# Start-up path: the first modulation's shift copy, the opening weight splits and the first matmul piece rearranged across ScalarE, VectorE and TensorE

A Trainium2 kernel in raw Bass, reviewed for correctness before it was run.

## The reference

~~~python
import jax, jax.numpy as jnp
from jax import lax
import numpy as np
D_MODEL = 2048
BATCH = 1
SEQ = 256
DEPTH = 1
CHUNK = 64
EPS = 1e-6
POOL_WIDTH = 1024
POOL_WINDOWS = (2, 4, 8, 16)
N_POOL_GROUPS = 4
POOL_GROUP = POOL_WIDTH // N_POOL_GROUPS
N_Q_HEADS = 16
N_KV_HEADS = 4
HEAD_DIM = 64
ATTN_WIDTH = N_Q_HEADS * HEAD_DIM
KV_WIDTH = N_KV_HEADS * HEAD_DIM
WINDOW = 128
WINDOW_CHUNKS = WINDOW // CHUNK
CONV_WIDTH = 1024
CONV_KERNEL = 31
N_BRANCHES = 3
IN_SPLITS = (POOL_WIDTH, POOL_WIDTH, ATTN_WIDTH, KV_WIDTH, KV_WIDTH, ATTN_WIDTH,
             CONV_WIDTH, CONV_WIDTH, CONV_WIDTH, N_BRANCHES * D_MODEL)
IN_WIDTH = 2 * POOL_WIDTH + 2 * ATTN_WIDTH + 2 * KV_WIDTH + 3 * CONV_WIDTH + N_BRANCHES * D_MODEL
kernel_name = "hybrid_pool_swa_conformer_parallel"
def rms_norm(x, g):
    xf = x.astype(jnp.float32)
    y = xf * lax.rsqrt(jnp.mean(xf * xf, axis=-1, keepdims=True) + EPS)
    return y.astype(x.dtype) * g
def layer_norm(x, g, b):
    xf = x.astype(jnp.float32)
    mu = jnp.mean(xf, axis=-1, keepdims=True)
    var = jnp.mean(jnp.square(xf - mu), axis=-1, keepdims=True)
    return ((xf - mu) * lax.rsqrt(var + EPS)).astype(x.dtype) * g + b
def multiscale_pool(u, pool_w, pool_scale):
    B, S, _ = u.shape
    ug = u.astype(jnp.float32).reshape(B, S, N_POOL_GROUPS, POOL_GROUP)
    cs = jnp.cumsum(ug, axis=1)
    t = jnp.arange(S)
    means = []
    for gi, w in enumerate(POOL_WINDOWS):
        c_g = cs[:, :, gi]
        prev = jnp.pad(c_g, ((0, 0), (w, 0), (0, 0)))[:, :S]
        cnt = jnp.minimum(t + 1, w).astype(jnp.float32)[None, :, None]
        means.append((c_g - prev) / cnt)
    mixed = (jnp.stack(means, axis=2) - ug).astype(u.dtype)
    y = jnp.einsum('bsgc,gcd->bsgd', mixed, pool_w)
    return y.reshape(B, S, POOL_WIDTH) * pool_scale
def window_attention(q, k, v, sink):
    B, S = q.shape[:2]
    nc = S // CHUNK
    grp = N_Q_HEADS // N_KV_HEADS
    qc = q.reshape(B, nc, CHUNK, N_KV_HEADS, grp, HEAD_DIM)
    pad = WINDOW_CHUNKS * CHUNK
    def band(t):
        tp = jnp.pad(t, ((0, 0), (pad, 0), (0, 0), (0, 0)))
        tp = tp.reshape(B, nc + WINDOW_CHUNKS, CHUNK, N_KV_HEADS, HEAD_DIM)
        return jnp.concatenate([tp[:, i:i + nc] for i in range(WINDOW_CHUNKS + 1)], axis=2)
    kb, vb = band(k), band(v)
    s = jnp.einsum('bnqhgd,bnkhd->bnhgqk', qc, kb).astype(jnp.float32) * (HEAD_DIM ** -0.5)
    n_keys = (WINDOW_CHUNKS + 1) * CHUNK
    key_chunk = jnp.arange(nc)[:, None] - WINDOW_CHUNKS + jnp.arange(n_keys)[None, :] // CHUNK
    valid = (key_chunk >= 0)[None, :, None, None, None, :]
    s = jnp.where(valid, s, -jnp.inf)
    sk = sink.astype(jnp.float32).reshape(1, 1, N_KV_HEADS, grp, 1, 1)
    m = jnp.maximum(jnp.max(s, axis=-1, keepdims=True), sk)
    p = jnp.exp(s - m)
    denom = jnp.sum(p, axis=-1, keepdims=True) + jnp.exp(sk - m)
    p = (p / denom).astype(v.dtype)
    o = jnp.einsum('bnhgqk,bnkhd->bnqhgd', p, vb)
    return o.reshape(B, S, ATTN_WIDTH)
def conformer_conv(a, b, dw, dw_b, ln_g, ln_b, pw):
    g = a * jax.nn.sigmoid(b)
    gp = jnp.pad(g, ((0, 0), (CONV_KERNEL - 1, 0), (0, 0)))
    y = lax.conv_general_dilated(gp, dw[:, None, :], window_strides=(1,), padding='VALID',
                                 dimension_numbers=('NWC', 'WIO', 'NWC'),
                                 feature_group_count=CONV_WIDTH) + dw_b
    y = jax.nn.silu(layer_norm(y, ln_g, ln_b))
    return y @ pw
def setup_inputs(seed: int = 0) -> dict:
    key = jax.random.key(seed)
    ks = jax.random.split(key, 20)
    f32 = jnp.float32
    def nrm(k, shape, scale):
        return jax.random.normal(k, shape, f32) * scale
    L, D = DEPTH, D_MODEL
    return {
        "x": nrm(ks[0], (BATCH, SEQ, D), 1.0),
        "c": nrm(ks[1], (BATCH, D), 1.0),
        "norm_g": 1.0 + nrm(ks[2], (L, D), 0.05),
        "w_ada": nrm(ks[3], (L, D, 3 * D), 0.5 * D ** -0.5),
        "b_ada": nrm(ks[4], (L, 3 * D), 0.01),
        "w_in": nrm(ks[5], (L, D, IN_WIDTH), D ** -0.5),
        "pool_w": nrm(ks[6], (L, N_POOL_GROUPS, POOL_GROUP, POOL_GROUP), POOL_GROUP ** -0.5),
        "pool_scale": 1.0 + nrm(ks[7], (L, POOL_WIDTH), 0.1),
        "attn_sink": nrm(ks[8], (L, N_Q_HEADS), 1.0),
        "conv_dw": nrm(ks[9], (L, CONV_KERNEL, CONV_WIDTH), CONV_KERNEL ** -0.5),
        "conv_dw_b": nrm(ks[10], (L, CONV_WIDTH), 0.01),
        "conv_ln_g": 1.0 + nrm(ks[11], (L, CONV_WIDTH), 0.05),
        "conv_ln_b": nrm(ks[12], (L, CONV_WIDTH), 0.01),
        "conv_pw": nrm(ks[13], (L, CONV_WIDTH, CONV_WIDTH), CONV_WIDTH ** -0.5),
        "w_branch_pool": nrm(ks[14], (L, POOL_WIDTH, D), POOL_WIDTH ** -0.5),
        "w_branch_attn": nrm(ks[15], (L, ATTN_WIDTH, D), ATTN_WIDTH ** -0.5),
        "w_branch_conv": nrm(ks[16], (L, CONV_WIDTH, D), CONV_WIDTH ** -0.5),
        "w_out": nrm(ks[17], (L, D, D), D ** -0.5),
        "final_g": 1.0 + nrm(ks[18], (D,), 0.05),
    }
def reference(x, c, norm_g, w_ada, b_ada, w_in, pool_w, pool_scale, attn_sink, conv_dw, conv_dw_b,
              conv_ln_g, conv_ln_b, conv_pw, w_branch_pool, w_branch_attn, w_branch_conv, w_out,
              final_g):
    B, S, _ = x.shape
    split_idx = np.cumsum(IN_SPLITS)[:-1].tolist()
    c_act = jax.nn.silu(c)
    for l in range(DEPTH):
        mod = c_act @ w_ada[l] + b_ada[l]
        shift, scale, gate = jnp.split(mod, 3, axis=-1)
        h = rms_norm(x, norm_g[l]) * (1 + scale[:, None]) + shift[:, None]
        proj = h @ w_in[l]
        pool_u, pool_z, q, k, v, attn_z, conv_a, conv_b, conv_z, gates = jnp.split(proj, split_idx, axis=-1)
        y_pool = multiscale_pool(pool_u, pool_w[l], pool_scale[l]) * jax.nn.silu(pool_z)
        y_attn = window_attention(q.reshape(B, S, N_Q_HEADS, HEAD_DIM),
                                  k.reshape(B, S, N_KV_HEADS, HEAD_DIM),
                                  v.reshape(B, S, N_KV_HEADS, HEAD_DIM),
                                  attn_sink[l]) * jax.nn.silu(attn_z)
        y_conv = conformer_conv(conv_a, conv_b, conv_dw[l], conv_dw_b[l], conv_ln_g[l], conv_ln_b[l],
                                conv_pw[l]) * jax.nn.silu(conv_z)
        g_pool, g_attn, g_conv = jnp.split(jax.nn.sigmoid(gates), 3, axis=-1)
        merged = (g_pool * (y_pool @ w_branch_pool[l])
                  + g_attn * (y_attn @ w_branch_attn[l])
                  + g_conv * (y_conv @ w_branch_conv[l]))
        x = x + gate[:, None] * (merged @ w_out[l])
    return rms_norm(x, final_g)
_drawn_inputs = setup_inputs
def setup_inputs(seed=0):
    import zlib
    import numpy as np
    out = dict(_drawn_inputs(seed))
    spreads = {}
    factors = {'norm_g': 6.072,
     'b_ada': 8.0,
     'pool_scale': 5.814,
     'attn_sink': 8.0,
     'conv_dw_b': 64.0,
     'conv_ln_g': 49.522,
     'conv_ln_b': 200.0}
    for name, (base, spread) in spreads.items():
        noise = np.random.default_rng([zlib.crc32(name.encode()), seed]).standard_normal(out[name].shape)
        drawn = base * np.exp(spread * noise) if base else spread * noise
        out[name] = __import__('jax').numpy.asarray(drawn.astype(out[name].dtype))
    for name, factor in factors.items():
        out[name] = (out[name] * factor).astype(out[name].dtype)
    return out
~~~

## The kernel before

This version passed the check below.

Parts that the change does not touch are left out, as marked.

~~~python
import concourse.bass as bass
from concourse import mybir
from contextlib import ExitStack
P = 128
D_MODEL, SEQ = 2048, 256
TH = SEQ // P
KT = D_MODEL // P
COLS = 512
PK = 4
RING = 4
EPS = 1e-6
BRANCH = 1024
BT = BRANCH // P
TAPS = 31
HEADS, KV_HEADS, HEAD_DIM = 16, 4, 64
GROUP = HEADS // KV_HEADS
CHUNK = 64
WINDOWS = (2, 4, 8, 16)
PAD = 16
SLOT = TAPS - 1 + SEQ
COL_POOL_U, COL_POOL_Z, COL_Q, COL_KV, COL_ATTN_Z = 0, 1024, 2048, 3072, 3584
COL_CONV_A, COL_CONV_B, COL_CONV_Z, COL_GATES = 4608, 5632, 6656, 7680
MASKED = -1e30
V_NORM_G, V_B_ADA, V_POOL_SCALE, V_DW_B, V_LN_G, V_LN_B, V_ROWS = 0, 16, 48, 56, 64, 72, 80
CHUNKS = [("a0", 4), ("b0", 4), ("a1", 4), ("b1", 4), ("u0", 4), ("u1", 4), ("zp0", 4), ("zp1", 4),
# ... lines 26 to 30 left out
OPEN = ("a0", "b0", "a1", "b1", "u0", "u1", "zp0")
QUARTERS = 4
WIDTH = len(OPEN)
OPENING = WIDTH * QUARTERS
STAY = 2
NUM, CHUNK_OF, END = {}, {}, {}
_m, _n = 0, 0
for _name, _pieces in CHUNKS:
    for _i in range(_pieces):
        _at = _i * WIDTH + OPEN.index(_name) if _name in OPEN else _m + _i
        CHUNK_OF[_at] = (_name, _i, _pieces)
        END[_name] = _at + 1
# ... lines 43 to 46 left out
M_END = _m
LOADS = [(_kind, 0, _i) for _kind in ("scale", "shift") for _i in range(4)]
for _k in range(QUARTERS):
    for _j in range(WIDTH):
        LOADS += [("weights", WIDTH * _k + _j, 0)]
        if _k + 1 < QUARTERS and 2 <= _j < 6:
            LOADS += [("shift", _k + 1, _j - 2), ("scale", _k + 1, _j - 2)]
GATE_AFTER = (112, 113, 115, 116, 118, 119, 121, 122, 124, 125, 127, 128, 130, 131, 133, 134)
for _m in range(OPENING, M_END):
    LOADS += [("weights", _m, 0)]
    if _m in GATE_AFTER:
        LOADS += [("gate", *divmod(GATE_AFTER.index(_m), 4))]
LOAD_OF = {load: g for g, load in enumerate(LOADS)}
RAWS = 6
SLOT_OF, BEFORE = [], []
_last = {_s: -1 for _s in range(RAWS)}
for _g in range(len(LOADS)):
    _s = _g % RAWS if _g <= LOAD_OF["weights", WIDTH * (QUARTERS - 1), 0] else min(range(RING), key=_last.get)
    SLOT_OF.append(_s)
    BEFORE.append(_last[_s])
    _last[_s] = _g
def load_of(m):
    return LOAD_OF["weights", m, 0]
def by_heads(load):
    return load[0] == "weights" and CHUNK_OF[load[1]][0][:2] == "ba"
def landed(g):
    return sum((32 if by_heads(load) else 16) for s, load in zip(SLOT_OF[:g + 1], LOADS) if s == SLOT_OF[g])
def shifts(g):
    return sum(load[0] == "shift" for load in LOADS[:g + 1])
def raws(g):
    return g + 1 - shifts(g)
HALVED = (1, WIDTH - 1, WIDTH)
TAPS_AT = {m: 4 for m in range(26, 88)}
QUAD = 32
def program(nc, a, out):
    F32 = mybir.dt.float32
    F32R = mybir.dt.float32r
    ALU = mybir.AluOpType
    ACT = mybir.ActivationFunctionType
    AX = mybir.AxisListType.X
    SHARE = 1280
    base = 16512
    KB = 1024
    def at(name, shape, dt, offset):
        return nc.alloc_sbuf_tensor_at(name, shape, dt, offset=base + offset)
    act_h = at("act_h", [P, KT, SEQ], F32R, 0)
    act_l = at("act_l", [P, KT, SEQ], F32R, 16 * KB)
    wh = at("wh", [P, RING, PK, COLS], F32R, 32 * KB)
    wl = at("wl", [P, RING, PK, COLS], F32R, 64 * KB)
    raw = [at(f"raw{s}", [P, PK, COLS], F32, offset * KB) for s, offset in enumerate((96, 104, 112, 120, 128, 184))]
    square_out = at("square_out", [P, D_MODEL], F32, 144 * KB)
    h_tmp = at("h_tmp", [P, PK, SEQ], F32, 136 * KB)
    x_chan = at("x_chan", [P, KT, SEQ], F32, 144 * KB)
    x_tok = at("x_tok", [P, TH, D_MODEL], F32, 160 * KB)
    ada_sums = at("ada_sums", [P, COLS], F32, 176 * KB)
    shift_rows = at("shift_rows", [P, COLS], F32, 178 * KB)
    c_wide = at("c_wide", [P, KT, QUAD], F32, 180 * KB)
    part = {name: at(f"part_{name}", [P, TH, COLS], F32, offset * KB)
            for name, offset in (("a1", 192), ("b1", 196), ("u0", 160), ("u1", 164), ("zp0", 140))}
# ... lines 106 to 171 left out
    with ctx:
        def bank(name, shape):
            return ctx.enter_context(nc.psum_tensor(name, shape, F32))
        def sem(name):
            return ctx.enter_context(nc.semaphore(name))
# ... lines 177 to 238 left out
        SOURCE = {"a0": (w_in, COL_CONV_A), "a1": (w_in, COL_CONV_A + COLS), "b0": (w_in, COL_CONV_B),
# ... lines 240 to 256 left out
        PARTS = WIDTH - STAY
# ... lines 258 to 264 left out
        UNITS = 2 * KV_HEADS
        PAIRS = GROUP // 2
# ... lines 267 to 275 left out
        def _(sp):
            sp.dma_start(c_in, a["c"][0].rearrange("(p k) -> p k", k=KT)).then_inc(c_loaded, 16)
            for g, (kind, q, i) in enumerate(LOADS):
# ... lines 279 to 282 left out
                if before >= 0 and LOADS[before][0] == "shift":
                    sp.wait_ge(shift_done, shifts(before))
                elif before >= 0:
                    sp.wait_ge(raw_done, raws(before))
# ... lines 287 to 306 left out
            for h in range(TH):
                for n in range(2):
                    cols = slice(SHARE // 2 * n, SHARE // 2 * (n + 1))
                    sp.wait_ge(out_ready, 2 * h + n + 1)
                    sp.dma_start(out_rows[:, h, cols], x_res[:, h, cols]).then_inc(stored, 16)
            sp.wait_ge(stored, 16 * 3 * TH)
        @block.gpsimd
        def _(pool):
# ... lines 315 to 328 left out
            nc.gpsimd.iota(inv_count[:, 3, :], pattern=[[1, PAD]], base=1, channel_multiplier=0,
                           allow_small_or_imprecise_dtypes=True).then_inc(counts_ready, 1)
            nc.gpsimd.memset(ones[:, :], 1.0)
            chained(nc.gpsimd.memset(mask[:, :], 0.0))
            nc.gpsimd.memset(mask[0:CHUNK, CHUNK:P], MASKED)
            nc.gpsimd.memset(mask[0:CHUNK, P + 3 * CHUNK:P + 4 * CHUNK], MASKED)
            nc.gpsimd.memset(mask[CHUNK:P, P:P + CHUNK], MASKED).then_inc(consts_ready, 1)
            pool.wait_ge(h_ready, KT)
            pool.dma_start(sinks, a["attn_sink"][0, :].partition_broadcast(P)).then_inc(sink_loaded, 16)
            pool.dma_start(pool_w[:, :, :, :], a["pool_w"][0].rearrange("g (k p) n -> p g k n", p=P)
# ... lines 339 to 348 left out
        def _(act):
            def split(m):
                if m < M_END:
                    g = load_of(m)
                    if m == WIDTH - 1:
                        act.wait_ge(first_loaded, 32)
                    else:
                        act.wait_ge(loaded[SLOT_OF[g]], landed(g))
                    if m >= RING:
                        act.wait_ge(used, m - RING + 1)
                    if m >= M_END - RING:
                        act.wait_ge(weights_gated, m - M_END + RING + 1)
                    low, rest = slice(0, PK // 2), slice(PK // 2, PK)
                    if m in HALVED:
                        nc.scalar.activation(wh[:, m % RING, low, :], raw[SLOT_OF[g]][:, low, :], ACT.Copy
                                             ).then_inc(half_high, 1)
                        act.wait_ge(loaded[SLOT_OF[g]], landed(g))
                        nc.scalar.activation(wh[:, m % RING, rest, :], raw[SLOT_OF[g]][:, rest, :], ACT.Copy
                                             ).then_inc(high_done, 1)
                        return
                    nc.scalar.activation(wh[:, m % RING], raw[SLOT_OF[g]][:, :, :], ACT.Copy).then_inc(high_done, 1)
            def evacuate(name, dst, func):
                act.wait_ge(used, END[name])
                nc.scalar.activation(dst, sums_of(name)[:, :, :], func).then_inc(acc_free[NUM[name] % 2], 1)
            def spread(dst, src, ready, count, signal):
                act.wait_ge(ready, count)
                nc.scalar.activation(dst, src, ACT.Copy).then_inc(signal, 1)
            def by_tiles(bank_):
                return bank_[:, :].rearrange("p (t s) -> p t s", t=4)
            act.wait_ge(c_loaded, 16)
            nc.scalar.activation(c_act, c_in, ACT.Silu).then_inc(c_ready, 1)
            for h in range(TH):
                act.wait_ge(x_loaded[h], 16)
                if h:
                    act.wait_ge(x_squared, h)
                nc.scalar.activation(square_out[:, :], x_tok[:, h, :], ACT.Square,
                                     accum_out=x_sum[:, h:h + 1]).then_inc(x_squared, 1)
            act.wait_ge(var_ready, 1)
            nc.scalar.activation(x_rstd, x_var, ACT.Sqrt).then_inc(root_ready, 1)
            for b in range(4):
                spread(x_chan[:, 4 * b:4 * b + 4, :], x_side(b), x_t, b + 1, x_copied)
            def copy_shift(q):
                spread(shift_rows[:, :], pb[:, 0:COLS], shift_done, 4 * (q + 1), shift_copied)
            def first_split_tile(t):
                act.wait_ge(first_loaded, 16)
                nc.scalar.activation(wh[:, 0, t, :], raw[SLOT_OF[load_of(0)]][:, t, :], ACT.Copy).then_inc(first_high, 1)
            def first_split_rest():
                g = load_of(0)
                tiles = slice(PK // 2, PK)
                act.wait_ge(loaded[SLOT_OF[g]], landed(g))
                nc.scalar.activation(wh[:, 0, tiles, :], raw[SLOT_OF[g]][:, tiles, :], ACT.Copy).then_inc(high_done, 1)
            def modulate_tile(t):
                act.wait_ge(first_products, 1)
                act.wait_ge(mod_ready, 1)
                nc.scalar.activation(act_h[:, t, :], h_tmp[:, t, :], ACT.Identity, bias=mod_shift[:, t:t + 1]
                                     ).then_inc(h_high, 1)
            def modulate_second():
                act.wait_ge(mod_ready, 2)
                act.wait_ge(h_ready, PK)
                for t in range(PK):
                    last = nc.scalar.activation(act_h[:, PK + t, :], x_chan[:, PK + t, :], ACT.Identity,
                                                scale=mod_scale[:, t:t + 1], bias=mod_shift[:, t:t + 1])
                last.then_inc(h_high, PK)
            def modulate(q):
                act.wait_ge(mod_ready, q + 1)
                act.wait_ge(h_ready, PK * q)
                for t in range(PK):
                    last = nc.scalar.activation(h_tmp[:, t, :], x_chan[:, PK * q + t, :], ACT.Identity,
                                                scale=mod_scale[:, t:t + 1], bias=mod_shift[:, t:t + 1])
                last.then_inc(h_full, 1)
                act.wait_ge(h_full, q - 1)
                nc.scalar.activation(act_h[:, PK * q:PK * q + PK, :], h_tmp[:, :, :], ACT.Copy).then_inc(h_high, PK)
            def keep(m):
                act.wait_ge(used, m + 1)
                for h in range(TH):
                    nc.scalar.activation(part[CHUNK_OF[m][0]][:, h, :], part_banks[part_turn(m, h) % 3], ACT.Copy
                                         ).then_inc(part_copied, 1)
            copy_shift(0)
            first_split_tile(0)
            first_split_tile(1)
            modulate_tile(0)
            modulate_tile(1)
            first_split_rest()
            modulate_tile(2)
            modulate_tile(3)
            for k in range(QUARTERS - 1):
                m = WIDTH * k
                split(m + 1)
                split(m + 2)
                if k == 1:
                    keep(m - 1)
                split(m + 3)
                split(m + 4)
                if k == 0:
                    keep(m + 2)
                    keep(m + 3)
                split(m + 5)
                if k == 0:
                    keep(m + 4)
                copy_shift(k + 1)
                split(m + 6)
                if k == 0:
                    keep(m + 5)
                if k == 0:
                    modulate_second()
                split(m + 7)
                if k:
                    modulate(k + 1)
            def softmax_exp(u):
                width = P * (u % 2 + 1)
                act.wait_ge(max_ready, u + 1)
                for g in range(GROUP):
                    cols = slice(g * width, (g + 1) * width)
                    nc.scalar.activation(probs[:, cols], probs[:, cols], ACT.Exp, bias=neg_max[:, g:g + 1],
                                         accum_out=denom[:, g:g + 1])
                nc.scalar.activation(sink_exp, sink_exp, ACT.Exp).then_inc(exp_done, 1)
            def copy_probs(u):
                width = COLS * (u % 2 + 1)
                act.wait_ge(probs_td, u + 1)
                nc.scalar.activation(probs_t[:, :, :].rearrange("p k c -> p (k c)")[:, 0:width],
                                     pb[:, 0:width], ACT.Copy).then_inc(probs_copied, 1)
            def take_heads(name, dst, func):
                act.wait_ge(used, END[name])
# ... lines 472 to 485 left out
            def square_result(j, h, ready):
                act.wait_ge(res_ready, ready)
                if j or h:
                    act.wait_ge(res_squared, TH * j + h)
                res = out_tmp[:, h, :] if j == 3 else x_res[:, h, bass.ts(j, COLS)]
                nc.scalar.activation(square_dump, res, ACT.Square,
                                     accum_out=out_sums[:, 4 * h + j:4 * h + j + 1]).then_inc(res_squared, 1)
            for m in range(OPENING - WIDTH - RING + 1, M_END):
                if m == 22:
                    evacuate("b0", glu_b[:, :, :], ACT.Sigmoid)
# ... lines 496 to 498 left out
                if m == 24:
                    act.wait_ge(pads_ready, 1)
                    spread(conv_slots[:, 2:6, TAPS - 1:SLOT], by_tiles(pb), glu_t, 1, glu_copied)
                if m == 27:
                    spread(conv_slots[:, 6:10, TAPS - 1:SLOT], by_tiles(pa), glu_t, 2, glu_copied)
                if m == 28:
                    act.wait_ge(part_done, 5)
                    nc.scalar.activation(pool_silu[0][:, :, :], part["zp0"][:, :, :], ACT.Silu).then_inc(part_silu, 1)
                    spread(pool_in[:, 0:4, PAD:PAD + SEQ], by_tiles(pb), u_t, 1, u_copied)
                if m == 30:
                    spread(pool_in[:, 4:8, PAD:PAD + SEQ], by_tiles(pa), u_t, 2, u_copied)
                if m == 31:
                    evacuate("zp1", pool_silu[1][:, :, :], ACT.Silu)
                if m in (35, 37):
                    b = (m - 35) // 2
                    act.wait_ge(y_t, 1 + b)
                    for t in range(4):
                        k = 4 * b + t
                        last = nc.scalar.activation(y_h[:, k, :], (pb, pa)[b][:, bass.ts(t, SEQ)], ACT.Copy,
                                                    scale=vec[:, V_POOL_SCALE + k:V_POOL_SCALE + k + 1])
                    last.then_inc(y_high, 1)
                if m == 59:
                    take_heads("za0", z_tok, ACT.Silu)
                if m == 61:
                    spread(zs_attn[:, 0:4, :], by_tiles(pa), z_t, 1, z_copied)
                if m == 63:
                    evacuate("kv", kv_tok[:, :, :], ACT.Copy)
# ... lines 526 to 608 left out
        def _(dve):
# ... lines 610 to 614 left out
            def split(m):
                if m in HALVED:
                    low, rest = slice(0, PK // 2), slice(PK // 2, PK)
                    dve.wait_ge(half_high, HALVED.index(m) + 1)
                    nc.vector.tensor_tensor(wl[:, m % RING, low, :], raw[SLOT_OF[load_of(m)]][:, low, :],
                                            wh[:, m % RING, low, :].bitcast(F32), ALU.subtract).then_inc(half_low, 1)
                    dve.wait_ge(high_done, m + 1)
                    nc.vector.tensor_tensor(wl[:, m % RING, rest, :], raw[SLOT_OF[load_of(m)]][:, rest, :],
                                            wh[:, m % RING, rest, :].bitcast(F32), ALU.subtract).then_inc(raw_done, 1)
                elif m < M_END:
                    dve.wait_ge(high_done, m + 1)
                    nc.vector.tensor_tensor(wl[:, m % RING], raw[SLOT_OF[load_of(m)]][:, :, :],
                                            wh[:, m % RING].bitcast(F32), ALU.subtract).then_inc(raw_done, 1)
                    if M_END - RING <= m + 2 < M_END:
                        gate_weights(m + 2)
# ... lines 630 to 670 left out
            def first_split_rest():
                tiles = slice(PK // 2, PK)
                dve.wait_ge(high_done, 1)
                nc.vector.tensor_tensor(wl[:, 0, tiles, :], raw[SLOT_OF[load_of(0)]][:, tiles, :],
                                        wh[:, 0, tiles, :].bitcast(F32), ALU.subtract).then_inc(raw_done, 1)
            def first_split_tile(t):
                dve.wait_ge(first_high, t + 1)
                nc.vector.tensor_tensor(wl[:, 0, t, :], raw[SLOT_OF[load_of(0)]][:, t, :], wh[:, 0, t, :].bitcast(F32),
                                        ALU.subtract).then_inc(first_low, 1)
            def modulation_columns(q):
                k = PK * q
                dve.wait_ge(mod_t, q + 1)
                if q:
                    dve.wait_ge(h_high, PK * q)
                    scale_part(q)
                groups = pb[:, 0:COLS].rearrange("p (t g r) -> p t g r", t=PK, g=PK)[:, :, :, 0]
                chained(nc.vector.tensor_reduce(mod_shift, groups, AX, ALU.add))
                nc.vector.tensor_tensor(mod_shift, mod_shift, vec[:, V_B_ADA + k:V_B_ADA + k + 4], ALU.add
# ... lines 689 to 699 left out
            def hidden_tile(t):
                dve.wait_ge(first_products, 1)
                dve.wait_ge(mod_ready, 1)
                dve.wait_ge(h_high, t + 1)
                nc.vector.scalar_tensor_tensor(act_l[:, t, :], h_tmp[:, t, :], mod_shift[:, t:t + 1],
                                               act_h[:, t, :].bitcast(F32), ALU.add, ALU.subtract).then_inc(h_ready, 1)
            def hidden_full():
                dve.wait_ge(mod_ready, 2)
                dve.wait_ge(h_ready, PK)
                for t in range(PK):
                    last = nc.vector.tensor_scalar(h_tmp[:, t, :], x_chan[:, PK + t, :], mod_scale[:, t:t + 1],
                                                   mod_shift[:, t:t + 1], ALU.mult, ALU.add)
                chained(last)
            def hidden_low(q):
                dve.wait_ge(h_high, PK * (q + 1))
                nc.vector.tensor_tensor(act_l[:, PK * q:PK * q + PK, :], h_tmp[:, :, :],
                                        act_h[:, PK * q:PK * q + PK, :].bitcast(F32), ALU.subtract).then_inc(h_ready, PK)
            def add_part(m):
                total = part[CHUNK_OF[m][0]]
# ... lines 719 to 723 left out
            def last_part(name):
                total = part[name][:, :, :]
                dve.wait_ge(used, END[name])
                dve.wait_ge(part_added, 4 * PARTS)
                ins = nc.vector.tensor_tensor(total, sums_of(name)[:, :, :], total, ALU.add)
                if name in NUM:
                    ins.then_inc(acc_free[NUM[name] % 2], 1)
                    dve.wait_ge(*freed(name))
                    nc.vector.engine_nop().then_inc(part_done, 1)
                else:
                    ins.then_inc(part_done, 1)
            dve.wait_ge(c_ready, 1)
            nc.vector.tensor_copy(c_wide[:, :, :], c_act.unsqueeze(2).broadcast_to([P, KT, QUAD])).then_inc(c_spread, 1)
            scale_piece(0, 0)
            dve.wait_ge(x_squared, 2)
            nc.vector.tensor_scalar(x_var, x_sum, 1.0 / D_MODEL, EPS, ALU.mult, ALU.add).then_inc(var_ready, 1)
            dve.wait_ge(var_ready, 1)
            inverse_root(x_rstd, x_var, newton, 1)
            for h in range(TH):
                last = nc.vector.tensor_scalar(x_tok[:, h, :], x_tok[:, h, :], x_rstd[:, h:h + 1], None, ALU.mult)
            last.then_inc(x_scaled, 1)
            scale_piece(0, 1)
            scale_piece(0, 2)
            scale_piece(0, 3)
            vectors()
            dve.wait_ge(first_scale_t, 1)
            chained(scale_part(0))
            first_scaled()
            first_split_tile(0)
            modulation_columns(0)
            first_split_tile(1)
            hidden_tile(0)
            hidden_tile(1)
            first_split_rest()
            hidden_tile(2)
            hidden_tile(3)
            def window_counts():
                dve.wait_ge(counts_ready, 1)
                for g in range(4):
                    chained(nc.vector.tensor_scalar(inv_count[:, g, :], inv_count[:, 3, :], float(WINDOWS[g]), None,
                                                    ALU.min))
                chained(nc.vector.reciprocal(inv_count[:, :, :], inv_count[:, :, :]))
            for k in range(QUARTERS - 1):
                m = WIDTH * k
                split(m + 1)
                split(m + 2)
                if k == 2:
                    add_part(m - 1)
                scale_piece(k + 1, 0)
                if k == 0:
                    window_counts()
                split(m + 3)
                scale_piece(k + 1, 1)
                if k:
                    add_part(m + 2)
                split(m + 4)
# ... lines 780 to 790 left out
                if k:
                    split(m + 7)
                    hidden_low(k + 1)
                else:
                    hidden_full()
                    hidden_low(k + 1)
                    split(m + 7)
            def conv_tap(i):
# ... lines 799 to 804 left out
                window, tap = conv_slots[:, t + 2, k:k + SEQ], taps[:, TAPS * t + k:TAPS * t + k + 1]
                sums = conv_slots[:, t, 0:SEQ]
                if k == 0:
                    if pair:
                        dve.wait_ge(conv_dve, i - 1)
                    ins = nc.vector.tensor_scalar(sums, window, tap, vec[:, V_DW_B + t:V_DW_B + t + 1],
                                                  ALU.mult, ALU.add)
                else:
                    dve.wait_ge(conv_dve, i - 1)
                    ins = nc.vector.scalar_tensor_tensor(sums, window, tap, sums, ALU.mult, ALU.add)
                ins.then_inc(conv_dve, 1)
            def pool_windows(i):
                dve.wait_ge(u_copied, i + 1)
                for g in (2 * i, 2 * i + 1):
# ... lines 819 to 827 left out
                    chained(nc.vector.tensor_tensor(early, early,
                                                    inv_count[:, g:g + 1, :].broadcast_to([P, 2, PAD]), ALU.mult))
                    tokens = u[:, :, PAD:2 * PAD]
                    nc.vector.tensor_tensor(tokens, early, tokens, ALU.subtract)
                    tokens = u[:, :, 2 * PAD:PAD + SEQ]
                    last = nc.vector.scalar_tensor_tensor(tokens, src[:, :, 2 * PAD:PAD + SEQ], 1.0 / WINDOWS[g],
                                                          tokens, ALU.mult, ALU.subtract)
                    if g == 2 * i:
# ... lines 836 to 906 left out
            def gate_piece(q, i):
# ... lines 908 to 911 left out
                for t in range(PK):
# ... lines 913 to 915 left out
                    else:
# ... lines 917 to 920 left out
                        last = nc.vector.scalar_tensor_tensor(gate_sums[:, :], src, column, gate_sums[:, :],
                                                              ALU.mult, ALU.add)
                    last.then_inc(gate_summed if t < PK - 1 else raw_done, 1)
            def residual(j):
                name, cols = f"o{j}", bass.ts(j, COLS)
# ... lines 926 to 942 left out
            for m in range(OPENING - WIDTH - RING + 1, M_END):
# ... lines 944 to 1010 left out
                if m in (112, 114):
                    b = (m - 112) // 2
                    low_halves(5 + b, y_h[:, 4 * b:4 * b + 4, :], y_l[:, 4 * b:4 * b + 4, :], (pa, pb)[b])
                if m in (113, 119, 125, 131):
                    dve.wait_ge(sums_high, (m - 113) // 6 + 1)
# ... lines 1016 to 1023 left out
                if m in (131, 133, 135, 137):
                    j = (m - 131) // 2
                    tiles = slice(4 * j, 4 * j + 4)
                    low_halves(7 + j, act_h[:, tiles, :], act_l[:, tiles, :], (pb, pb, pa, pb)[j])
                if m in (140, 144, 148):
                    if m == 140:
# ... lines 1030 to 1046 left out
            assert taps_done == BT * TAPS
            cols = slice(3 * COLS, D_MODEL)
            for h in range(TH):
                rest = x_res[:, h, cols]
                dve.wait_ge(tile_summed, h + 1)
                nc.vector.tensor_tensor(out_tmp[:, h, :], sums_of("o3")[:, h, :], rest, ALU.add).then_inc(res_ready, 1)
                dve.wait_ge(res_ready, 4 + h)
                nc.vector.tensor_tensor(rest, out_tmp[:, h, :], final_rows[:, cols], ALU.mult)
                dve.wait_ge(res_squared, 3 * TH + h + 1)
                total = out_sum[:, h:h + 1]
# ... lines 1057 to 1059 left out
                inverse_root(out_rstd[:, h:h + 1], total, newton[:, h:h + 1], 3 + h)
                nc.vector.engine_nop().then_inc(rstd_ready, 1)
                for lo in (0, SHARE // 2):
                    some = x_res[:, h, lo:lo + SHARE // 2]
                    nc.vector.tensor_scalar(some, some, out_rstd[:, h:h + 1], None, ALU.mult).then_inc(out_ready, 1)
        @block.tensor
        def _(pe):
            def products(lhs_h, lhs_l, k, slot, i, sums, h, begin, end):
                tokens = slice(P * h, P * (h + 1))
                xh, xl = lhs_h[:, k, tokens], lhs_l[:, k, tokens]
                nc.tensor.matmul(sums, xh, wh[:, slot, i, :], start=begin, stop=False)
                nc.tensor.matmul(sums, xh, wl[:, slot, i, :], start=False, stop=False)
                return nc.tensor.matmul(sums, xl, wh[:, slot, i, :], start=False, stop=end)
            def split_ready(m, i):
                if m in HALVED and i == 0:
                    pe.wait_ge(half_low, HALVED.index(m) + 1)
                elif i == (PK // 2 if m in HALVED else 0):
                    pe.wait_ge(raw_done, raws(load_of(m)))
            def piece(lhs_h, lhs_l, k0, m, sums, first, last):
                for i in range(PK):
                    split_ready(m, i)
                    for h in range(TH):
                        ins = products(lhs_h, lhs_l, k0 + i, m % RING, i, sums[:, h, :], h,
                                       first and i == 0, last and i == PK - 1)
                ins.then_inc(used, 1)
            def first_piece(sums):
                for i in range(PK):
                    pe.wait_ge(h_ready, i + 1)
                    if i < PK // 2:
                        pe.wait_ge(first_low, i + 1)
                    if i == PK // 2:
                        pe.wait_ge(raw_done, raws(load_of(0)))
                    for h in range(TH):
                        ins = products(act_h, act_l, i, 0, i, sums[:, h, :], h, i == 0, False)
                ins.then_inc(used, 1)
            def transpose4(dst, src, ready):
                for t in range(4):
                    for h in range(TH):
                        ins = nc.tensor.transpose(dst[:, SEQ * t + P * h:SEQ * t + P * (h + 1)],
                                                  src(h, t), ident[:, :])
                ins.then_inc(ready, 1)
            def block_of(buf, col=0):
                return lambda h, t: buf[:, h, col + P * t:col + P * (t + 1)]
            def shift_piece(q, i):
                g = LOAD_OF["shift", q, i]
                pe.wait_ge(loaded[SLOT_OF[g]], landed(g))
                if q and i == 0:
                    pe.wait_ge(mod_ready, q)
                for t in range(PK):
                    rows = slice(QUAD * t, QUAD * (t + 1))
                    ins = nc.tensor.matmul(pb[rows, 0:COLS], c_wide[:, PK * i + t, :], raw[SLOT_OF[g]][:, t, :],
                                           start=(i == 0), stop=(i == 3), tile_position=(0, QUAD * t))
                ins.then_inc(shift_done, 1)
            def scale_sums(q):
                pe.wait_ge(raw_done, raws(LOAD_OF["scale", q, 3]))
                pe.wait_ge(consts_ready, 1)
                for t in range(PK):
                    ins = nc.tensor.matmul(scale_columns(q)[:, t:t + 1], ada_sums[:, P * t:P * (t + 1)], ones[:, 0:1],
                                           start=True, stop=True)
                return ins
            def modulation(q):
                pe.wait_ge(shift_copied, q + 1)
                for t in range(PK):
                    ins = nc.tensor.transpose(pb[:, P * t:P * (t + 1)], shift_rows[:, P * t:P * (t + 1)], ident[:, :])
                if q:
                    ins = scale_sums(q)
                ins.then_inc(mod_t, 1)
            def halves(m):
                for h in range(TH):
                    turn = part_turn(m, h)
                    if 3 <= turn < 3 + 2 * PARTS:
                        pe.wait_ge(part_copied, turn - 2)
                    elif turn >= 3:
                        pe.wait_ge(part_added, turn - 2 - 2 * PARTS)
                    for i in range(PK):
                        if h == 0:
                            split_ready(m, i)
                        ins = products(act_h, act_l, PK * (m // WIDTH) + i, m % RING, i, part_banks[turn % 3], h,
                                       i == 0, i == PK - 1)
                ins.then_inc(used, 1)
            def x_transposes(b):
                if b >= 2:
                    pe.wait_ge(x_copied, b - 1)
                dst = x_side(b)
                for t in range(4):
                    for h in range(TH):
                        ins = nc.tensor.transpose(dst[:, t, P * h:P * (h + 1)],
                                                  x_tok[:, h, COLS * b + P * t:COLS * b + P * (t + 1)], ident[:, :])
                ins.then_inc(x_t, 1)
# ... lines 1149 to 1158 left out
            pe.wait_ge(tap_loaded, 16)
            nc.tensor.transpose(pa[:, 0:V_ROWS], vec_rows[0:V_ROWS, :], ident[0:V_ROWS, 0:V_ROWS])
            for t in range(BT):
                ins = nc.tensor.transpose(pa[:, P + TAPS * t:P + TAPS * (t + 1)], tap_rows[0:TAPS, P * t:P * (t + 1)],
                                          ident[0:TAPS, 0:TAPS])
            ins.then_inc(vec_t, 1)
            def busy(columns):
                nc.tensor.matmul(pa[:, COLS:COLS + columns], ident[:, :], x_tok[:, 0, 0:columns], start=True, stop=True)
            busy(2 * P)
            shift_piece(0, 2)
# ... lines 1169 to 1177 left out
            for k in range(QUARTERS - 1):
                if k:
                    pe.wait_ge(h_ready, PK * (k + 1))
                for j in range(WIDTH):
                    m = WIDTH * k + j
                    if m == 0:
                        first_piece(sums_of(OPEN[0]))
                    elif j < STAY:
                        piece(act_h, act_l, PK * k, m, sums_of(OPEN[j]), k == 0, False)
                    else:
                        halves(m)
                    if 1 <= j < 5:
                        shift_piece(k + 1, j - 1)
                    if j == 5:
                        modulation(k + 1)
            pe.wait_ge(h_ready, KT)
            def pool_mix(i):
                pe.wait_ge(mixed_ready, i + 1)
                pe.wait_ge(pool_w_loaded, 16)
                pe.wait_ge(u_copied, i + 1)
                dst = (pb, pa)[i]
                for h in range(TH):
                    for gg in range(2):
# ... lines 1201 to 1243 left out
            def column_sums(dst, ready):
                nc.tensor.matmul(dst, ones[:, :], ln_stat[:, :], start=True, stop=True).then_inc(ready, 1)
            for m in range(OPENING - WIDTH, M_END - RING):
                name, i, pieces = CHUNK_OF[m]
# ... lines 1248 to 1364 left out
_INPUTS = ["x", "c", "norm_g", "w_ada", "b_ada", "w_in", "pool_w", "pool_scale", "attn_sink", "conv_dw",
           "conv_dw_b", "conv_ln_g", "conv_ln_b", "conv_pw", "w_branch_pool", "w_branch_attn",
           "w_branch_conv", "w_out", "final_g"]
def kernel(**inputs):
# ... lines 1369 to 1373 left out
    for name in _INPUTS:
        array = np.ascontiguousarray(inputs[name])
        arrays[f"in_{name}"] = array
        args[name] = nc.dram_tensor(f"in_{name}", array.shape, mybir.dt.from_np(array.dtype),
                                    kind="ExternalInput").ap()
    out = nc.dram_tensor("out", (1, SEQ, D_MODEL), mybir.dt.float32, kind="ExternalOutput").ap()
# ... lines 1380 to 1383 left out
~~~

## The change

The change shortens the latency from the last shift load to the first matmuls. ScalarE and VectorE each copy half of the first shift rows out of PSUM, and the transposes wait for both halves. The first matmul piece starts on the high half of tile 0 as soon as ScalarE has written it, and adds the low half when VectorE delivers it. Weight piece 5 is also split in two halves so TensorE can begin on it sooner, and the first partial-sum evacuation moves ahead of the split of piece 4.

~~~diff
--- before.py
+++ after.py
@@ -74,9 +74,9 @@
 def shifts(g):
     return sum(load[0] == "shift" for load in LOADS[:g + 1])
 def raws(g):
     return g + 1 - shifts(g)
-HALVED = (1, WIDTH - 1, WIDTH)
+HALVED = (1, WIDTH - 2, WIDTH - 1, WIDTH)
 TAPS_AT = {m: 4 for m in range(26, 88)}
 QUAD = 32
 def program(nc, a, out):
     F32 = mybir.dt.float32
@@ -387,9 +387,10 @@
             nc.scalar.activation(x_rstd, x_var, ACT.Sqrt).then_inc(root_ready, 1)
             for b in range(4):
                 spread(x_chan[:, 4 * b:4 * b + 4, :], x_side(b), x_t, b + 1, x_copied)
             def copy_shift(q):
-                spread(shift_rows[:, :], pb[:, 0:COLS], shift_done, 4 * (q + 1), shift_copied)
+                cols = slice(0, COLS if q else COLS // 2)
+                spread(shift_rows[:, cols], pb[:, cols], shift_done, 4 * (q + 1), shift_copied)
             def first_split_tile(t):
                 act.wait_ge(first_loaded, 16)
                 nc.scalar.activation(wh[:, 0, t, :], raw[SLOT_OF[load_of(0)]][:, t, :], ACT.Copy).then_inc(first_high, 1)
             def first_split_rest():
@@ -437,11 +438,12 @@
                 split(m + 2)
                 if k == 1:
                     keep(m - 1)
                 split(m + 3)
+                if k == 0:
+                    keep(m + 2)
                 split(m + 4)
                 if k == 0:
-                    keep(m + 2)
                     keep(m + 3)
                 split(m + 5)
                 if k == 0:
                     keep(m + 4)
@@ -748,8 +750,10 @@
             vectors()
             dve.wait_ge(first_scale_t, 1)
             chained(scale_part(0))
             first_scaled()
+            dve.wait_ge(shift_done, 4)
+            nc.vector.tensor_copy(shift_rows[:, COLS // 2:COLS], pb[:, COLS // 2:COLS]).then_inc(shift_copied, 1)
             first_split_tile(0)
             modulation_columns(0)
             first_split_tile(1)
             hidden_tile(0)
@@ -1083,15 +1087,26 @@
                                        first and i == 0, last and i == PK - 1)
                 ins.then_inc(used, 1)
             def first_piece(sums):
                 for i in range(PK):
-                    pe.wait_ge(h_ready, i + 1)
                     if i < PK // 2:
                         pe.wait_ge(first_low, i + 1)
                     if i == PK // 2:
                         pe.wait_ge(raw_done, raws(load_of(0)))
+                    if i == 0:
+                        pe.wait_ge(h_high, 1)
+                        for h in range(TH):
+                            tokens = act_h[:, 0, P * h:P * (h + 1)]
+                            nc.tensor.matmul(sums[:, h, :], tokens, wh[:, 0, 0, :], start=True, stop=False)
+                            nc.tensor.matmul(sums[:, h, :], tokens, wl[:, 0, 0, :], start=False, stop=False)
+                        pe.wait_ge(h_ready, 1)
+                        for h in range(TH):
+                            nc.tensor.matmul(sums[:, h, :], act_l[:, 0, P * h:P * (h + 1)], wh[:, 0, 0, :],
+                                             start=False, stop=False)
+                        continue
+                    pe.wait_ge(h_ready, i + 1)
                     for h in range(TH):
-                        ins = products(act_h, act_l, i, 0, i, sums[:, h, :], h, i == 0, False)
+                        ins = products(act_h, act_l, i, 0, i, sums[:, h, :], h, False, False)
                 ins.then_inc(used, 1)
             def transpose4(dst, src, ready):
                 for t in range(4):
                     for h in range(TH):
@@ -1117,9 +1132,9 @@
                     ins = nc.tensor.matmul(scale_columns(q)[:, t:t + 1], ada_sums[:, P * t:P * (t + 1)], ones[:, 0:1],
                                            start=True, stop=True)
                 return ins
             def modulation(q):
-                pe.wait_ge(shift_copied, q + 1)
+                pe.wait_ge(shift_copied, q + 2)
                 for t in range(PK):
                     ins = nc.tensor.transpose(pb[:, P * t:P * (t + 1)], shift_rows[:, P * t:P * (t + 1)], ident[:, :])
                 if q:
                     ins = scale_sums(q)
~~~

## The check

The check is the build for the chip, then a run in the instruction-level simulator with its race detector on. The run must end, and the outputs must be finite and agree with the reference within bounds. The ways it can end:

A. it passes
B. a data race: two accesses to the same memory (SBUF, PSUM or DRAM) that nothing orders, a PSUM bank conflict among them
C. a semaphore race: a wait that different increments can meet, or an increment or clear that is not ordered with a wait and can change what the wait sees
D. deadlock or hang: instructions wait on each other for ever, whether the build finds the cycle, the simulator stops, or the run times out
E. NaN or inf turns up in an output or on the way
F. wrong values: finite, but they differ from the reference by more than the check allows
G. a read of memory that was never written or still holds another tile's data, or an access out of bounds
H. the build refuses the kernel: no space, an operand or instruction that the hardware rules do not allow, or a check of the builder such as low-precision accumulation
I. the chip stops the program with an error

## The review, before the run

**Shift copy (highest risk).** `shift_piece(0, i)` accumulates into `pb[rows, 0:COLS]`, which is 512 fp32 and therefore exactly one 2 KiB bank, on all 128 partitions. After `shift_done` reaches 4, ScalarE reads `pb[:, 0:256]`. VectorE reads `pb[:, COLS // 2:COLS]` behind its own `dve.wait_ge(shift_done, 4)`.

- Both engines wait on the same TensorE increment, and neither waits on the other. The bytes are disjoint, but bank and partitions are the same.
- The Trainium skill, "PSUM — Partial Sum Buffer", says two engines on one bank and 32-partition quadrant collide even when both only read and their columns differ.
- The old code had one reader here. Splitting by partitions at 64 would have been clean; splitting by columns is not.
- VectorE reaches the copy after `first_scaled()`, while ScalarE enters `copy_shift(0)` after its x copies. No other semaphore separates the two reads.

Byte ordering around the copy is sound. `modulation(0)` overwrites `pb` only after `shift_copied` reaches 2, so both reads are finished. `copy_shift(1)` rewrites all of `shift_rows` after `shift_done` 8, which TensorE signals after `modulation(0)`.

**`shift_copied` counts.** Quarter 0 adds 2, and quarters 1 to 3 add 1 each, giving 2, 3, 4, 5. The waits `q + 2` ask for 2, 3, 4, 5. The ScalarE increment for q = 1 cannot replace VectorE's first one, because `shift_piece(1, 3)` comes after TensorE's wait for 2.

**Deadlock at the new VectorE wait.** The load of shift (0,3) is g = 7. It reuses the slot of g = 1, scale (0,1), which VectorE finished earlier. ScalarE already waited for `shift_done` 4 before `first_split_tile(0)`, and VectorE's own `first_split_tile(0)` waits for that. The new wait therefore adds no new cycle.

**HALVED = (1, 5, 6, 7).** ScalarE, VectorE and TensorE all visit these pieces in ascending order. `HALVED.index(m) + 1` gives 1, 2, 3, 4 on `half_high` and `half_low`. Piece 5 still adds one `high_done` and one `raw_done`, so `landed` and `raws` hold. `m == WIDTH - 1` still selects only piece 6 for `first_loaded`. Ring slot 1 is released by `used` ≥ 2. In `halves(5)`, tiles 0 and 1 wait for `half_low` 2, and tile 2 waits for `raw_done`.

**`keep(2)` before `split(4)`.** It needs `used` ≥ 3. `halves(2)` needs split 2, which is already done. `shift_piece(1,0)` uses load g = 11 and needs the slot of shift (0,1). Turns 0 and 1 wait for nothing. `halves(3)` turn 3 needs `part_copied` 1, which now arrives earlier. The VectorE work covered by `raw_done` for piece 2 still precedes the write of `part_a1`.

**`first_piece`.** For tile 0, each of the two banks gets `start=True` once, then high×low, then low×high, so all three products remain. Later tiles pass `begin=False`. `h_high` ≥ 1 comes from `modulate_tile(0)`, which follows the ScalarE x copies and waits for `first_products` and `mod_ready`; earlier readers of the sum banks stay ordered. `act_l` tile 0 is read only after `h_ready` 1. `first_low` 1 covers `wh` and `wl` tile 0. `ins` is last set at i = 3.

**Shapes, initialisation, numerics.** The two half copies cover all 512 columns of `shift_rows`, and both sides are fp32. Only the order of matmuls on different banks changes; each bank adds the same products in the same order, so values stay the same. No tensor is added to SBUF or PSUM.

**Least trust.** The paired reads of `pb[:, 0:COLS]` by ScalarE and VectorE. Every other suspicion closes on a line of code. This one closes only if the detector ignores two unordered reads of one bank.

Chances: A 0.37, B 0.54, C 0.03, D 0.02, E 0.01, F 0.01, G 0.01, H 0.01, I 0.00.

Forecast: B

## The result

The version failed with a data race.

~~~text
PsumBankConflict: PSUM bank conflict (core 0): Activation READ(side_b) and the earlier DVE READ(side_b) both use PSUM bank 6, partitions 0-31, and nothing orders them: the earlier instruction is DVE instruction #34 and engine Activation is only synchronized with DVE instructions through #24. Two engines may not access one 2048-byte PSUM bank within the same 32-partition quadrant at the same time, reads included and whether or not their bytes overlap (here partitions 0-127 on DVE and 0-127 on Activation): the bank is one single-ported RAM per partition and the hardware does not arbitrate. On trn2 the NEFF runs to completion and NRT reports TRAINIUM_NC_ERROR_TYPE_PSUM_COLLISION (NRT_EXEC_COMPLETED_WITH_ERR, code 1004), a colliding read can return corrupted data and a colliding Activation or DVE write is mostly dropped; measured for every pairing of a PE write, an Activation read or write and a DVE read or write in one block, clean across quadrants and across banks. Order the two with a semaphore wait, or put them on different banks. (neuron-cc's scheduler fences such pairs, in a pass concourse does not run; Tile serializes the accesses to each PSUM bank.)
Prior Instruction I-1418 : DVE TensorCopy wait:S[shift_done]>=4 out=[dt.float32@shift_rows_64_set+256:[[512, 128], [1, 256]]] in=[dt.float32@side_b_set+256:[[1024, 128], [1, 256]]]  update:S[shift_copied]++1
Current Instruction I-588 : ACT Activation wait:S[shift_done]>=4 out=[dt.float32@shift_rows_64_set:[[512, 128], [1, 256]]] in=[dt.float32@side_b_set:[[1024, 128], [1, 256]], 0, 1, 0] func=ActivationFunctionType.Copy  update:S[shift_copied]++1
~~~

## The repair

A later version passed the same check. Against the failing version:

~~~diff
--- before.py
+++ after.py
@@ -382,20 +382,19 @@
                 if h:
                     act.wait_ge(x_squared, h)
                 nc.scalar.activation(square_out[:, :], x_tok[:, h, :], ACT.Square,
                                      accum_out=x_sum[:, h:h + 1]).then_inc(x_squared, 1)
             act.wait_ge(var_ready, 1)
             nc.scalar.activation(x_rstd, x_var, ACT.Sqrt).then_inc(root_ready, 1)
             for b in range(4):
                 spread(x_chan[:, 4 * b:4 * b + 4, :], x_side(b), x_t, b + 1, x_copied)
             def copy_shift(q):
-                cols = slice(0, COLS if q else COLS // 2)
-                spread(shift_rows[:, cols], pb[:, cols], shift_done, 4 * (q + 1), shift_copied)
+                spread(shift_rows[:, :], pb[:, 0:COLS], shift_done, 4 * (q + 1), shift_copied)
             def first_split_tile(t):
                 act.wait_ge(first_loaded, 16)
                 nc.scalar.activation(wh[:, 0, t, :], raw[SLOT_OF[load_of(0)]][:, t, :], ACT.Copy).then_inc(first_high, 1)
             def first_split_rest():
                 g = load_of(0)
                 tiles = slice(PK // 2, PK)
                 act.wait_ge(loaded[SLOT_OF[g]], landed(g))
                 nc.scalar.activation(wh[:, 0, tiles, :], raw[SLOT_OF[g]][:, tiles, :], ACT.Copy).then_inc(high_done, 1)
             def modulate_tile(t):
@@ -745,20 +744,18 @@
                 last = nc.vector.tensor_scalar(x_tok[:, h, :], x_tok[:, h, :], x_rstd[:, h:h + 1], None, ALU.mult)
             last.then_inc(x_scaled, 1)
             scale_piece(0, 1)
             scale_piece(0, 2)
             scale_piece(0, 3)
             vectors()
             dve.wait_ge(first_scale_t, 1)
             chained(scale_part(0))
             first_scaled()
-            dve.wait_ge(shift_done, 4)
-            nc.vector.tensor_copy(shift_rows[:, COLS // 2:COLS], pb[:, COLS // 2:COLS]).then_inc(shift_copied, 1)
             first_split_tile(0)
             modulation_columns(0)
             first_split_tile(1)
             hidden_tile(0)
             hidden_tile(1)
             first_split_rest()
             hidden_tile(2)
             hidden_tile(3)
             def window_counts():
@@ -1127,19 +1124,19 @@
                 ins.then_inc(shift_done, 1)
             def scale_sums(q):
                 pe.wait_ge(raw_done, raws(LOAD_OF["scale", q, 3]))
                 pe.wait_ge(consts_ready, 1)
                 for t in range(PK):
                     ins = nc.tensor.matmul(scale_columns(q)[:, t:t + 1], ada_sums[:, P * t:P * (t + 1)], ones[:, 0:1],
                                            start=True, stop=True)
                 return ins
             def modulation(q):
-                pe.wait_ge(shift_copied, q + 2)
+                pe.wait_ge(shift_copied, q + 1)
                 for t in range(PK):
                     ins = nc.tensor.transpose(pb[:, P * t:P * (t + 1)], shift_rows[:, P * t:P * (t + 1)], ident[:, :])
                 if q:
                     ins = scale_sums(q)
                 ins.then_inc(mod_t, 1)
             def halves(m):
                 for h in range(TH):
                     turn = part_turn(m, h)
                     if 3 <= turn < 3 + 2 * PARTS:
~~~

## Which parts matter

Each of these was run through the same check:

- only the part of the repair at lines 391 to 392 (from `cols = slice(0, COLS if q else COLS // 2)`) of the failing version: failed with a data race, as before
- only the part of the repair at lines 754 to 755 (from `dve.wait_ge(shift_done, 4)`) of the failing version: deadlocked ("DeadlockException: Deadlock detected! / simulate(): machine quiescent with 25 timeline(s) still parked — deadlock: /   core 0 I-1420: parked on SemWait { wait: SyncWait { sync_type: semaphore, id: 151, ant_name: Some("mod_transposed"), wait_mode: sem_ge_imm, wait_value: Some(1), wait_reg: None }, receive_overhead_ns: 7 }")
- only the part of the repair at lines 1136 to 1136 (from `pe.wait_ge(shift_copied, q + 2)`) of the failing version: failed with a data race, as before
- the repair without its part at lines 391 to 392 (from `cols = slice(0, COLS if q else COLS // 2)`) of the failing version: produced NaN or inf ("NonfiniteError: side_b has 1024 nan elements, 50%")
- the repair without its part at lines 754 to 755 (from `dve.wait_ge(shift_done, 4)`) of the failing version: failed with a data race, as before
- the repair without its part at lines 1136 to 1136 (from `pe.wait_ge(shift_copied, q + 2)`) of the failing version: deadlocked ("DeadlockException: Deadlock detected! / simulate(): machine quiescent with 25 timeline(s) still parked — deadlock: /   core 0 I-1420: parked on SemWait { wait: SyncWait { sync_type: semaphore, id: 151, ant_name: Some("mod_transposed"), wait_mode: sem_ge_imm, wait_value: Some(1), wait_reg: None }, receive_overhead_ns: 7 }")

## Why

**The fault.** Two engines read one PSUM bank, and nothing orders the reads. For q = 0 the changed `copy_shift` makes ScalarE read `pb[:, 0:256]`, through `cols = slice(0, COLS if q else COLS // 2)`. The new VectorE line `nc.vector.tensor_copy(shift_rows[:, COLS // 2:COLS], pb[:, COLS // 2:COLS])` reads columns 256 to 511.

512 fp32 columns are 2048 bytes, one bank. The message places both reads in bank 6 (`side_b`) on partitions 0-127, so every quadrant is shared. Disjoint columns do not separate the reads.

**The order of events.** TensorE raises `shift_done` to 4. VectorE passes `dve.wait_ge(shift_done, 4)`, and ScalarE passes the same threshold inside `spread`. That common signal orders each read after the matmuls, but not one read against the other. Each copy then adds one to `shift_copied`, on which only TensorE is seen to wait.

In the simulated run the VectorE copy came first. It is DVE instruction #34, while ScalarE was synchronised with VectorE only through #24, so the detector reported ScalarE's read.

**What removes it.** The repair has three parts, and no part or pair of parts passes.

- Deleting the VectorE wait and copy removes the second reader, which is the cure. Every run that kept these lines still raced: the ScalarE part alone, the wait part alone, and both together.
- Widening `copy_shift` back to `pb[:, 0:COLS]` restores coverage. Without it, columns 256 to 511 of `shift_rows` are not filled, and the run gave "side_b has 1024 nan elements, 50%". The count fits `modulation_columns(0)`: its view of `pb` takes 4 tiles × 4 groups × 128 partitions = 2048 elements. Tiles 2 and 3, half of them, come from the unfilled columns.
- Setting `pe.wait_ge(shift_copied, q + 1)` restores the count. Without it, and with the VectorE copy gone, the run deadlocks.

**The deadlock in code order.** ScalarE runs `copy_shift(0)`, which adds one to `shift_copied`. After two `first_split_tile` calls it reaches `modulate_tile(0)`, which waits for `first_products` and then `mod_ready`; `copy_shift(1)` comes later. TensorE's `modulation(0)` needs `shift_copied` ≥ 2 before it signals `mod_t`. VectorE's `modulation_columns(0)` waits for `mod_t` ≥ 1.

So VectorE waits for TensorE, and TensorE waits for a second increment that only `copy_shift(1)` could give. ScalarE cannot get there, because it waits for `mod_ready`, whose first increment needs the modulation columns that VectorE has not formed. The message's parked wait on `mod_transposed` with value 1 fits this. That `mod_transposed` is `mod_t`, and the line that raises `mod_ready`, are in parts not printed.

**Cure or silence.** This is a cure. After the repair ScalarE alone reads that bank at this point, and TensorE's overwrite waits for `shift_copied`.

**Not involved.** The four-entry `HALVED`, the earlier `keep(m + 2)` and the reordered `first_piece` are untouched by the repair, and the repaired version passes with them.

**Not settled.** The runs do not show whether the parallel copy could be kept. Splitting by partitions at 64 would put the two engines on different quadrants (not run). Making VectorE wait for ScalarE's copy would order the reads but serialise them (not run). The runs also do not say which line DVE #24 is.

## On a chip

Yes, whenever the two copies overlap in time: the Trainium skill page "PSUM — Partial Sum Buffer" reports that ScalarE and VectorE reads of one bank and quadrant raise `PSUM_COLLISION`, even at disjoint columns, and that the readers mostly get wrong data. The page reports that such a run ends with status 1004, though near the edge of the overlap wrong data can come without the error; the modulation shift of the first four tiles could be corrupted. This rests on that page and on the tool message; how often the two copies would overlap on a chip is not shown.

## The review in hindsight

The forecast was right. The step that decided it was "Both engines wait on the same TensorE increment, and neither waits on the other. The bytes are disjoint, but bank and partitions are the same." It worked out that 512 fp32 columns fill one bank and applied the rule that reads count too. The tool message says the same.

It kept 0.37 for a pass, on the ground that the fault "closes only if the detector ignores two unordered reads of one bank". That was doubt about the checker, not about the code.

The counts it worked out for `shift_copied` (2, 3, 4, 5) agree with the part runs: once the VectorE increment is removed, leaving `q + 2` in place deadlocks. Its clearance of `HALVED`, of the moved `keep` and of `first_piece` is borne out by the repaired version, which passes with all three.

## What to carry to other kernels

When a PSUM copy is shared between ScalarE and VectorE, check bank and 32-partition quadrant, not bytes alone: accesses to two column halves of one 2 KiB bank on the same quadrant can collide when nothing orders them, even if both are reads. Two waits on the same producer order each engine after the producer and say nothing about one against the other. When such a split is taken back, the copy's coverage, the second reader and the semaphore threshold must change together; here the partial reversals ended in a race, a deadlock or NaN.
